# A change to a kernel

A Trainium2 kernel in Tile for eight cores. Each change is traced through the code before it is run; then its result is given, and at the end why.

## The inputs

From the reference program:

~~~python
D_MODEL = 1024
BATCH = 1
SEQ = 1024
DEPTH = 2
A_HEADS = 8
A_HEAD_DIM = 64
A_WIDTH = A_HEADS * A_HEAD_DIM
A_KV_RANK = 128
IDX_HEADS = 8
IDX_DIM = 64
TOPK_MAX = 256
Q_BLOCK = 128
POOL_WINDOWS = (2, 4, 8, 16)
POOL_WIDTH = D_MODEL - A_WIDTH
POOL_GROUP = POOL_WIDTH // len(POOL_WINDOWS)
EVEN_SPLITS = (A_WIDTH, A_WIDTH + A_KV_RANK, A_WIDTH + A_KV_RANK + IDX_HEADS * IDX_DIM, A_WIDTH + A_KV_RANK + IDX_HEADS * IDX_DIM + IDX_DIM, A_WIDTH + A_KV_RANK + IDX_HEADS * IDX_DIM + IDX_DIM + IDX_HEADS)
EVEN_IN = EVEN_SPLITS[-1] + POOL_WIDTH
C_HEADS = 8
C_HEAD_DIM = 128
C_WIDTH = C_HEADS * C_HEAD_DIM
CONV_WIDTH = 4
CHUNK = 64
ODD_SPLITS = (3 * C_WIDTH, 4 * C_WIDTH, 4 * C_WIDTH + C_HEADS)
ODD_IN = 4 * C_WIDTH + 2 * C_HEADS
D_FF = 4 * D_MODEL
N_EVEN = (DEPTH + 1) // 2
N_ODD = DEPTH // 2
ROPE_THETA = 10000.0
NORM_EPS = 1e-6
NEG_SCORE = -1e30
kernel_name = 'hybrid_dsa_pool_gdn_trunk'
~~~

The reference program's inputs, by name, type and shape, before any split over the cores:

~~~text
x: bfloat16 [1, 1024, 1024]
mix_norm: bfloat16 [2, 1024]
mlp_norm: bfloat16 [2, 1024]
w_ff1: bfloat16 [2, 1024, 4096]
w_ff2: bfloat16 [2, 4096, 1024]
ev_w_in: bfloat16 [1, 1024, 1736]
ev_kv_norm: bfloat16 [1, 128]
ev_w_uk: bfloat16 [1, 128, 64]
ev_w_uv: bfloat16 [1, 128, 64]
ev_pool_w: bfloat16 [1, 4, 128, 128]
ev_pool_scale: bfloat16 [1, 512]
ev_w_out: bfloat16 [1, 1024, 1024]
od_w_in: bfloat16 [1, 1024, 4112]
od_conv_w: bfloat16 [1, 4, 3072]
od_a_log: bfloat16 [1, 8]
od_dt_bias: bfloat16 [1, 8]
od_o_norm: bfloat16 [1, 128]
od_w_out: bfloat16 [1, 1024, 1024]
final_norm: bfloat16 [1024]
~~~

## The kernel

This version passes the check below. Parts that the changes do not touch are left out, as marked.

~~~python
from statistics import NormalDist
import numpy as np
import ml_dtypes
import concourse.bass as bass
from concourse import mybir
BF = mybir.dt.bfloat16
F = mybir.dt.float32
A = mybir.AluOpType
AF = mybir.ActivationFunctionType
X = mybir.AxisListType.X
ALL8 = [list(range(8))]
BIG = 1.0e30
# ... lines 13 to 15 left out
PIECES = ((0, 1), (2, 3), (4, 5), (6,), (7,))
PIECE = {b: (q, i) for q, p in enumerate(PIECES) for i, b in enumerate(p)}
def input_shard_spec():
    return {}
def _tables():
    pos = np.arange(1024)
    inv = (10000.0 ** (-np.arange(0, 64, 2, dtype=np.float32) / 64)).astype(np.float32)
    ang = pos[:, None].astype(np.float32) * inv[None, :]
    ta = np.zeros((1024, 96), np.float32)
    ta[:, 0:32] = np.cos(ang)
    ta[:, 32:64] = np.sin(ang)
    ta[:, 64] = pos
    q = np.array([NormalDist().inv_cdf(1.0 - 256.0 / (p + 1)) if p > 256 else -3.0 for p in pos])
    ta[:, 67] = np.clip(q, -3.0, 3.0)
    ta[:, 65] = np.where(pos < 256, -0.5 * BIG, 3.0e38)
    ta[:, 66] = np.where(pos < 256, 0.0, 1.0)
    pt = np.zeros((8, 144, 4, 128), np.float32)
    for c in range(8):
        t = c * 128 + np.arange(128)[None, :]
        s = c * 128 + np.arange(-16, 128)[:, None]
        for g, w in enumerate((2, 4, 8, 16)):
            m = ((s <= t) & (s > t - w) & (s >= 0)) / np.minimum(t + 1, w) - (s == t)
            pt[c, 0:128, g] = m[16:]
# ... lines 39 to 44 stand in the diff
    cb[:, 3] = np.where(i[None, :] >= i[:, None], 0.0, -BIG)
    cb[:, 4] = np.where(((i[:, None] % 2 == 0) & (i[None, :] == i[:, None] + 1)) | (i[:, None] == i[None, :]), -1.0, 0.0)
    s = 2
    for lv in range(6):
        same = (i[:, None] // (2 * s)) == (i[None, :] // (2 * s))
# ... lines 50 to 58 stand in the diff
def kernel(tc, ins, outs):
    nc = tc.nc
    V, S, G, T, D = nc.vector, nc.scalar, nc.gpsimd, nc.tensor, nc.sync
# ... lines 62 to 65 left out
    cf_d = nc.inline_tensor(cf_np, name="tab_cf")
    st_d = nc.inline_tensor(st_np, name="tab_st")
    pid = D.partition_id()
    def after(inst, dep):
        tc.add_manual_dep(inst.ins, dep.ins.name, mybir.DependencyInfo(mybir.DependencyClass.Sync, mybir.DependencyReason.DATA), reason="gate")
    def bc(ap, n):
        return ap.unsqueeze(2).broadcast_to([ap.shape[0], ap.shape[1], n])
    def mid(ap, n):
        return ap.unsqueeze(1).broadcast_to([ap.shape[0], n, ap.shape[1]])
    def blk(ap):
        return ap.rearrange("p (k t) -> p k t", t=128)
    def gather(dst, src):
        with tc.collective(replica_groups=ALL8, shared_outs=[dst], sems=1) as cc:
            (recv,) = cc.sems
            cc.remote_dma_broadcast_einops(dst, src, remote_sem=recv, repeat="R p f -> S p R f")
            cc.wait_inc(recv, 16, acquire=[dst])
    order = tc.manual_schedule(engines={mybir.EngineType.Activation, mybir.EngineType.Pool})
    with order, tc.sbuf_pool(name="cst", bufs=1) as cst, tc.sbuf_pool(name="ring", bufs=1) as ring, tc.psum_pool(name="ps", bufs=1) as ps:
        def pA(name):
            return ps.tile([128, 1024], F, name=name, tag="A", bufs=2)
        def pB(name, dt=F):
            return ps.tile([128, 512], F, name=name, tag="B", bufs=4) if dt is F else ps.tile([128, 1024], BF, name=name, tag="B", bufs=4)
        gate = [None]
        def wchunk(name, dmas):
            t = ring.tile([128, 4096], BF, name=name, tag="w", bufs=RING)
            for o, i in dmas(t[:]):
                d = D.dma_start(out=o, in_=i)
# ... lines 93 to 96 left out
        def full(src):
            return lambda t: [(t.rearrange("p (k c) -> p k c", k=4), src.rearrange("(k p) c -> p k c", p=128))]
        def cols(src):
            return lambda t: [(t.rearrange("p (k c) -> p k c", k=8), src.rearrange("(k p) c -> p k c", p=128))]
        def quart(src):
            return lambda t: [(t.rearrange("p (k c) -> p k c", k=16), src.rearrange("(k p) c -> p k c", p=128))]
        def table(name):
            S.preload_act_table_set(name)
        LNEXP, SILU, EXPT = "natural_log_exp_and_others", "silu_and_others", "exp_and_others"
        table(LNEXP)
        epst = cst.tile([128, 1], F, name="epst")
        V.memset(epst[:], 1e-6)
        def rpow(out, in_, p, scale=1.0):
            S.activation(out=out, in_=in_, func=AF.Ln, bias=epst[0:out.shape[0], :], scale=scale)
            S.activation(out=out, in_=out, func=AF.Exp, scale=p)
# ... lines 112 to 118 stand in the diff
        vecs = cst.tile([128, 64], F, name="vecs")
        crow = cst.tile([12, 128], BF, name="crow")
        cvw = cst.tile([128, 12], F, name="cvw")
        hg = cst.tile([128, 8, 128], BF, name="hg")
        wh = cst.tile([128, 8, 4, 128], BF, name="wh")
        wba = cst.tile([128, 8, 2], BF, name="wba")
# ... lines 125 to 131 stand in the diff
            return [wchunk("w2_%d_%d" % (l, c), quart(ins["w_ff2"][l, (c % 2) * 2048:(c % 2 + 1) * 2048, (c // 2) * 256:(c // 2 + 1) * 256])) for c in range(8)]
        def pH(name):
            return [pB(name + "0"), pB(name + "1")]
        def reg(hp, co):
            return hp[co % 2][:, (co // 2) * 128:(co // 2 + 1) * 128]
        def wout(hp, yT, wo, ks, first, last, co):
            for j, k in enumerate(ks):
                T.matmul(reg(hp, co), lhsT=wo[k // 4][:, (k % 4) * 1024 + co * 128:(k % 4) * 1024 + (co + 1) * 128], rhs=yT[:, k, :], start=(first and j == 0), stop=(last and j == len(ks) - 1), skip_group_check=True)
        def evac_h(hp, co, l):
            if l == 0:
                V.tensor_copy(out=hT[:, co, :], in_=reg(hp, co))
            else:
                V.tensor_tensor(out=hT[:, co, :], in0=reg(hp, co), in1=hT[:, co, :], op=A.add)
            S.activation(out=hg[:, co, :], in_=hT[:, co, :], func=AF.Copy, scale=vecs[:, 16 + 8 * l + co:17 + 8 * l + co])
        def mlp(l, w1, w2, pool, done):
# ... lines 147 to 150 left out
            for c in range(8):
# ... lines 152 to 158 left out
                if c == 1:
# ... lines 160 to 162 left out
                    V.tensor_scalar(out=r2[:], in0=rp[:, 0:128], scalar1=1.0 / 1024, scalar2=1e-6, op0=A.mult, op1=A.add)
                    V.reciprocal(out=r2[:], in_=r2[:])
            for q in range(4):
                for u in range(2):
                    mo = pA("mo")
# ... lines 168 to 172 left out
                    V.tensor_tensor(out=hT[:, co, :], in0=hT[:, co, :], in1=t[:], op=A.add)
                    done(co)
        with tc.sbuf_pool(name="att", bufs=1) as at:
# ... lines 176 to 185 left out
            S.dma_start(out=cb[:, 0, :], in_=cb_d[:, 0:128])
            D.dma_start(out=x0[:], in_=ins["x"][0, bass.ds(pid * 128, 128), :])
            D.dma_start(out=wA[:, :, 0:128], in_=winr[:, :, 512:640])
# ... lines 189 to 195 stand in the diff
            D.dma_start(out=rows[37:38, :], in_=ins["od_o_norm"][:, :])
            D.dma_start(out=rows[38:46, :], in_=ins["final_norm"][:].rearrange("(k p) -> k p", p=128))
            D.dma_start(out=wk2[:, 0:64], in_=ins["ev_w_uk"][0])
            D.dma_start(out=wk2[:, 64:128], in_=ins["ev_w_uv"][0])
            wQ = wchunk("wQ", cols(win[:, 0:512]))
            D.dma_start(out=st[:], in_=st_d[:, :])
            cmask = at.tile([128, 1040], F, name="cmask", tag="f32t")
            G.iota(cmask[:, 0:1024], pattern=[[1, 1024]], base=0, channel_multiplier=0, allow_small_or_imprecise_dtypes=True)
            G.tensor_scalar(out=cmask[:, 0:1024], in0=cmask[:, 0:1024], scalar1=tab[:, 64:65], scalar2=-BIG, op0=A.is_gt, op1=A.mult)
# ... lines 205 to 211 left out
            T.transpose(vp0[:, 0:16], rows[0:16, :], ident[0:16, 0:16])
            V.tensor_copy(out=g0[:], in_=vp0[:, 0:16])
            for k in range(8):
                T.transpose(tp[:, k * 128:(k + 1) * 128], x0[:, k * 128:(k + 1) * 128], ident)
            for j in range(4):
                T.matmul(wps[:], lhsT=x0[:, 0:128], rhs=x0[:, 0:512], start=True, stop=True)
            tpv = blk(tp[:])
            xg = at.tile([128, 8, 128], F, name="xg", tag="f32s", bufs=3)
            hnT = at.tile([128, 2, 8, 128], BF, name="hnT")
            for hf in range(2):
                sl = slice(hf * 4, hf * 4 + 4)
                V.tensor_tensor(out=xg[:, sl, :], in0=tpv[:, sl, :], in1=bc(g0[:, sl], 128), op=A.mult)
                S.copy(out=hnT[:, 0, sl, :], in_=xg[:, sl, :])
            for hf in range(2):
                sl = slice(hf * 4, hf * 4 + 4)
                V.tensor_tensor(out=hnT[:, 1, sl, :], in0=xg[:, sl, :], in1=hnT[:, 0, sl, :], op=A.subtract)
# ... lines 228 to 298 left out
            def heads_rope(pp, eng):
# ... lines 300 to 303 left out
                eng.tensor_copy(out=hl[:, 0, :, 1, :], in_=hl[:, 0, :, 0, :])
                eng.tensor_tensor(out=hl[:, 1, :, 0, :], in0=qr[:], in1=hl[:, 0, :, 0, :], op=A.subtract)
                eng.tensor_copy(out=hl[:, 1, :, 1, :], in_=hl[:, 1, :, 0, :])
                return hl
            def heads_T(hl, name, eng):
                qT = at.tile([128, 2, 8, 128], BF, name=name + "T")
                for z in range(2):
                    qps = pB(name + "tp", BF)
                    for hh in range(8):
                        T.transpose(qps[:, hh * 128:(hh + 1) * 128], hl[:, z, hh, :, :].rearrange("p a d -> p (a d)"), ident)
                    if z == 0 or eng is not V:
# ... lines 315 to 327 left out
            gate[0] = G.tensor_copy(out=gt[:], in_=ev2[:, 0, 0:1])
            qiT = heads_T(qi_hl, "qi", V)
            S.activation(out=pqs[:], in_=pq[:, 0:512], func=AF.Copy, scale=rstd[:])
            wU = wchunk("wU", cols(win[:, 1224:1736]))
            D.dma_start(out=xh[:], in_=ins["x"][0].rearrange("(a b) c -> a b c", b=16)[bass.ds((pid * 8 + 63) & 63, 1), :, :].rearrange("a b c -> (a b) c"))
            D.dma_start(out=pt[:].rearrange("p g t -> p (g t)"), in_=pt_d[bass.ds(pid, 1), 0:128, :].rearrange("a p f -> (a p) f"))
# ... lines 334 to 340 stand in the diff
            odw = ins["od_w_in"][0].rearrange("(k p) c -> p k c", p=128)
            for c in (1, 2, 0, 3):
                D.dma_start(out=wh[:, :, c, :], in_=odw[:, :, bass.ds(pid * 128 + c * 1024, 128)])
            for c in range(2):
                D.dma_start(out=wba[:, :, c:c + 1], in_=odw[:, :, bass.ds(pid + 4096 + 8 * c, 1)])
            D.dma_start(out=hs2[:, 0:1], in_=ins["od_a_log"][0:1, bass.ds(pid, 1)].broadcast_to([128, 1]))
            D.dma_start(out=hs2[:, 1:2], in_=ins["od_dt_bias"][0:1, bass.ds(pid, 1)].broadcast_to([128, 1]))
            w1a = load_w1(0)
            acc = at.tile([128, 1024], F, name="acc")
            for hh in range(8):
                sp = [pB("sp0"), pB("sp1")] if hh % 3 == 2 else pA("sp")
# ... lines 352 to 360 left out
                if hh == 4:
                    q_hl = heads_rope(pqs[:], G)
                if hh == 0:
                    V.tensor_scalar(out=acc[:], in0=rel[:], scalar1=wi[:, 0:1], scalar2=None, op0=A.mult)
                else:
                    V.scalar_tensor_tensor(out=acc[:], in0=rel[:], scalar=wi[:, hh:hh + 1], in1=acc[:], op0=A.mult, op1=A.add)
            s2 = at.tile([128, 1], F, name="s2")
            sqj = at.tile([128, 256], BF, name="sqj")
            S.activation(out=sqj[:], in_=acc[:, 0:256], func=AF.Square, scale=1.0 / 16, accum_out=s2[:])
# ... lines 370 to 486 left out
            def pair(j, yps, last):
# ... lines 488 to 491 left out
                T.transpose(ytp[:, 0:128], ya[:].rearrange("p a d -> p (a d)"), ident)
# ... lines 493 to 507 left out
        with tc.sbuf_pool(name="gdn", bufs=1) as gd:
            hs = gd.tile([128, 2], F, name="hs")
            dg = gd.tile([128, 12, 128], BF, name="dg")
            for j in range(12):
                G.tensor_scalar(out=dg[:, j, :], in0=ident, scalar1=cvw[:, j:j + 1], scalar2=None, op0=A.mult)
            zz = [[gd.tile([128, 4, 128], BF, name="zz%d_%d" % (lv, g)) for g in range(2)] for lv in range(6)]
            for lv in range(6):
                for g in range(2):
                    G.tensor_copy(out=zz[lv][g][:], in_=mid(ident, 4))
            evf = [gd.tile([128, 8, 64 * len(p_)], F, name="evh%d" % q) for q, p_ in enumerate(PIECES)]
            snf = [gd.tile([128, 64 * len(p_)], F, name="snd%d" % q) for q, p_ in enumerate(PIECES)]
            evh = [e[:].bitcast(BF) for e in evf]
            snd = [e[:].bitcast(BF) for e in snf]
            rsn = gd.tile([128, 129], F, name="rsn")
# ... lines 522 to 531 stand in the diff
                    if co == 0:
                        stn.append(pB("stn"))
                    T.matmul(stn[0][:, 0:128], lhsT=ones, rhs=sqn[:, co, :], start=(co == 0), stop=(co == 7), skip_group_check=True)
                    T.matmul(stn[0][:, 128:129], lhsT=sqn[:, co, :], rhs=ones[:, 0:1], start=False, stop=(co == 7), skip_group_check=True)
                def send(dst, src, i):
                    cc[0].remote_dma_broadcast_einops(dst, src, remote_sem=cc[0].sems[i], repeat="R p f -> S p R f")
                def done0(co):
                    q, i = PIECE[co]
                    S.activation(out=snd[q][:, i * 128:(i + 1) * 128], in_=hT[:, co, :], func=AF.Copy, scale=vecs[:, 8 + co:9 + co])
                    V.tensor_tensor(out=sqn[:, co, :], in0=hT[:, co, :], in1=hT[:, co, :], op=A.mult)
                    if not cc:
                        cc.append(col.__enter__())
                    if i == len(PIECES[q]) - 1:
                        send(evf[q][:], snf[q][:], q)
# ... lines 546 to 555 stand in the diff
            G.tensor_copy(out=hs[:], in_=hs2[:])
            gt2 = gd.tile([128, 1], F, name="gt2")
# ... lines 558 to 568 stand in the diff
                xp = [g2.tile([128, 1028], BF, name="xp%d" % c) for c in range(3)]
                for c in range(3):
                    G.memset(xp[c][:, 0:3], 0.0)
                def pj(c, n):
                    return kp_[n][:] if c == 1 else vqp[c][:, n * 512:(n + 1) * 512]
                def proj(c, ks, ns=(0, 1)):
                    for n in ns:
                        for k in ks:
                            T.matmul(pj(c, n), lhsT=wh[:, k, c, :], rhs=hnt(k, 4 * n, 4 * n + 4), start=(k == 0), stop=(k == 7))
                def proj_ba(ks):
                    for k in ks:
                        for n in range(8):
                            T.matmul(bap[:, 2 * n:2 * n + 2], lhsT=hnt(k, n, n + 1).rearrange("p a t -> p (a t)"), rhs=wba[:, k, :], start=(k == 0 and n == 0), stop=(k == 7), skip_group_check=True)
                def evac_p(c, n):
                    V.tensor_tensor(out=blk(xp[c][:, 3 + 512 * n:515 + 512 * n]), in0=blk(pj(c, n)), in1=rb[:, 4 * n:4 * n + 4, :], op=A.mult)
                qsT = g2.tile([128, 1024], BF, name="qsT")
                ksT = [g2.tile([128, 512], BF, name="ksT%d" % g) for g in range(2)]
                vs = g2.tile([128, 1024], BF, name="vs")
# ... lines 587 to 602 stand in the diff
                V.tensor_scalar(out=ba[:, 1, :], in0=ba[:, 1, :], scalar1=hs[:, 1:2], scalar2=None, op0=A.add)
                na = g2.tile([128, 2, 8], F, name="na")
                V.scalar_tensor_tensor(out=na[:], in0=ba[:], scalar=-1.0, in1=ba[:], op0=A.mult, op1=A.max)
                evac_p(1, 1)
                ea = g2.tile([128, 1], F, name="ea")
                S.activation(out=ea[:], in_=hs[:, 0:1], func=AF.Exp)
                S.activation(out=na[:], in_=na[:], func=AF.Exp, scale=-1.0)
                S.activation(out=na[:], in_=na[:], func=AF.Ln, bias=1.0)
# ... lines 611 to 619 stand in the diff
                    cpk = pB("cpk")
                    conv(1, cpk[:], n)
                    ek = g2.tile([128, 512], F, name="ek%d" % n)
# ... lines 623 to 638 stand in the diff
                xX = [g2.tile([128, 4, 128], BF, name="xX%d" % g) for g in range(2)]
                xT = [g2.tile([128, 4, 128], BF, name="xT%d" % g) for g in range(2)]
                d1p, kkp = [None, None], [None, None]
                ssk = pB("ssk")
                def pe_kk(g):
                    kkp[g] = pB("kkp")
                    for n in range(4):
                        s_ = slice(n * 128, (n + 1) * 128)
                        T.matmul(kkp[g][:, s_], lhsT=ksT[g][:, s_], rhs=ksT[g][:, s_], start=True, stop=True)
                def pe_ss(g):
# ... lines 649 to 672 stand in the diff
                    xp2 = pB("xp2", BF)
# ... lines 674 to 742 stand in the diff
                        T.transpose(ktm[:, n * 128:(n + 1) * 128], ksT[n // 4][:, (n % 4) * 128:(n % 4 + 1) * 128], ident)
# ... lines 744 to 759 stand in the diff
                            hold["v"] = pA("cpv")
                        cp = hold["v"]
                        for n in ns:
                            for j in range(4):
                                T.matmul(cp[:, n * 128:(n + 1) * 128], lhsT=xp[2][:, n * 128 + j:n * 128 + j + 128], rhs=dg[:, 8 + j, :], start=(j == 0), stop=(j == 3))
                    return f
                def act_v():
# ... lines 767 to 773 stand in the diff
                            hold["q"] = pA("cpq")
                        conv(0, hold["q"][:, n * 512:(n + 1) * 512], n, js)
                    return f
                def act_q(n):
                    h_ = slice(n * 512, (n + 1) * 512)
                    S.activation(out=qsT[:, h_], in_=hold["q"][:, h_], func=AF.Silu)
                    V.tensor_tensor(out=gq[:, 4 * n:4 * n + 4, 1, :], in0=blk(qsT[:, h_]), in1=blk(egb[:, h_]), op=A.mult)
                def dve_at(hf):
# ... lines 782 to 784 left out
                    V.tensor_tensor(out=kdat[:, 4 * hf:4 * hf + 4, 1, :], in0=blk(qkp[:]), in1=D2[:, 4 * hf:4 * hf + 4, :], op=A.mult)
                def z_pair(n):
                    zp = pA("zgp")
                    for u in range(2):
                        for k in range(8):
                            T.matmul(zp[:, u * 128:(u + 1) * 128], lhsT=hnt(k, n + u, n + u + 1).rearrange("p a t -> p (a t)"), rhs=wh[:, k, 3, :], start=(k == 0), stop=(k == 7))
# ... lines 791 to 804 stand in the diff
                        return ap.rearrange("p n (b u s) -> p (n b) u s", u=2, s=sz)[:, :, u, :]
                    def half1(ap, u):
                        return ap.rearrange("p (b u s) -> p b u s", u=2, s=sz)[:, :, u, :]
                    for g in range(2):
                        yp = pB("yp")
# ... lines 810 to 816 stand in the diff
                            nx = pB("nx")
                            for n in range(4):
                                T.matmul(nx[:, n * 64:(n + 1) * 64], lhsT=xT[g][:, n, :], rhs=half1(z_[:, n, :], 0), start=True, stop=True)
                            V.tensor_copy(out=half(xX[g][:], 0), in_=nx[:, 0:256].rearrange("p (m s) -> p m s", s=sz))
                        nt = pB("nt")
# ... lines 822 to 828 stand in the diff
                AQ = [g2.tile([128, 2, 2, 128], BF, name="AQ%d" % u) for u in range(4)]
                def prod_v(u):
                    vp = pB("vp")
                    for n in range(2):
# ... lines 833 to 839 stand in the diff
                            S.activation(out=dst, in_=src, func=AF.Copy, scale=sc)
                def prod_q(u):
                    mq = pB("mq")
                    for n in range(2):
                        m = 2 * u + n
                        s_ = slice(n * 256, (n + 1) * 256)
                        T.matmul(mq[:, s_], lhsT=ident, rhs=gq[:, m, :, :].rearrange("p a d -> p (a d)"), start=True, stop=False)
                        T.matmul(mq[:, s_], lhsT=vkc[u][:, n, 1, :], rhs=kdat[:, m, :, :].rearrange("p a d -> p (a d)"), start=False, stop=True)
                    dst = AQ[u][:].rearrange("p n a d -> p (n a d)")
                    if u % 2 == 0:
                        V.tensor_copy(out=dst, in_=mq[:])
# ... lines 851 to 870 stand in the diff
                St = [None]
                oss = g2.tile([128, 8], F, name="oss")
                osq = g2.tile([128, 128], BF, name="osq", bufs=2)
                og = g2.tile([128, 8, 128], BF, name="og")
                fo = g2.tile([128, 8], F, name="fo")
                ob = g2.tile([128, 8, 128], BF, name="ob")
                ops_ = []
                def square_o(n):
                    S.activation(out=osq[:], in_=ops_[n], func=AF.Square, accum_out=oss[:, n:n + 1])
                    V.tensor_tensor(out=og[:, n, :], in0=ops_[n], in1=zs[:, n, :], op=A.mult)
                for n in range(8):
                    at_, kd_ = kdat[:, n, 1, :], kdat[:, n, 0, :]
                    val = vkc[n // 2][:, n % 2, 0, :]
# ... lines 884 to 896 left out
                        T.matmul(o_, lhsT=Qn, rhs=St[n][:], start=False, stop=True)
                    ops_.append(o_)
# ... lines 899 to 915 stand in the diff
                    cc.remote_dma_broadcast_einops(oal[:], ob[:], remote_sem=recv, rearrange="R P S F -> S P R F")
                    cc.wait_inc(recv, 16, acquire=[oal[:]])
                wrm = pA("wrm")
                for j in range(18):
                    T.matmul(wrm[:, 0:512], lhsT=ident, rhs=ksT[0][:], start=True, stop=True)
                oT = g2.tile([128, 8, 128], BF, name="oT")
                for hf in range(2):
                    otp = pB("otp", BF)
                    for k in range(4):
                        T.transpose(otp[:, k * 128:(k + 1) * 128], oal[:, 4 * hf + k, :], ident)
# ... lines 926 to 928 left out
                    else:
                        S.activation(out=o_, in_=otp[:, 0:512], func=AF.Copy, scale=vecs[:, 37:38])
                hp = pH("hp2")
                for co in range(8):
                    wout(hp, oT, wo2, tuple(range(8)), True, True, co)
# ... lines 934 to 940 stand in the diff
            yal = [e[:].bitcast(BF) for e in yaf]
            ysd = [e[:].bitcast(BF) for e in ysf]
# ... lines 943 to 945 left out
            col = tc.collective(replica_groups=ALL8, shared_outs=[e[:] for e in yaf], sems=len(PIECES))
            cc = []
            def tail(co):
                q, i = PIECE[co]
                if co == 0:
                    fin["st"] = pB("stf")
                    cc.append(col.__enter__())
                ftp = pB("ftp")
                T.transpose(ftp[:, 0:128], fin[co][:], identF)
                T.matmul(fin["st"][:, 0:1], lhsT=sqf[:, co, :], rhs=ones[:, 0:1], start=(co == 0), stop=(co == 7))
                V.tensor_copy(out=ysd[q][:, i * 128:(i + 1) * 128], in_=ftp[:, 0:128])
                if co == 7:
                    rpow(ysf[q][:, 64:65], fin["st"][:, 0:1], -0.5, scale=1.0 / 1024)
                if i == len(PIECES[q]) - 1:
                    cc[0].remote_dma_broadcast_einops(yaf[q][:], ysf[q][:], remote_sem=cc[0].sems[q], repeat="R p f -> S p R f")
                if co == 7:
                    for q in range(len(PIECES)):
# ... lines 963 to 968 stand in the diff
                if co > 0:
                    tail(co - 1)
# ... lines 971 to 973 left out
            for r in range(8):
                sc = yaf[-1][:, r, 64:65]
                for q, p_ in enumerate(PIECES):
                    o_, i_ = yo[:, r, p_[0] * 128:(p_[-1] + 1) * 128], yal[q][:, r, 0:128 * len(p_)]
                    if r in (2, 5):
                        S.activation(out=o_, in_=i_, func=AF.Copy, scale=sc)
                    else:
                        V.tensor_scalar(out=o_, in0=i_, scalar1=sc, scalar2=None, op0=A.mult)
                D.dma_start(out=outs[0][0, r * 128:(r + 1) * 128, :], in_=yo[:, r, :])
~~~

## The check

Each version is built for the chip and then run in the instruction-level simulator with its race detector on. The run must end, and the outputs must be finite and agree with the reference within bounds. A version can fail by a data race, a semaphore race, a deadlock, NaN or inf, wrong values, a read of memory that it has not written, or a refusal by the build. The simulator fills memory that was never written with NaN and refuses most reads of bytes that still belong to an earlier tile. Tile gives a tile its slot at its first write; tiles of one tag take their slots in the order in which the code first writes them, while other ready work may be reordered; a deadlock over slots is found when the kernel is built.

## Change 1, to the kernel above

~~~diff
--- before.py
+++ after.py
@@ -39,6 +39,7 @@
             pt[c, 128:144, g] = m[:16]
     i = np.arange(128)
     cb = np.zeros((128, 12, 128), np.float32)
+    cb[:, 11] = np.where(i[:, None] <= i[None, :], 1.0, 0.0)
     cb[:, 0] = np.eye(128)
     cb[:, 1] = 1.0
     cb[:, 2] = np.where(i[None, :] > i[:, None], 0.0, -BIG)
@@ -50,9 +51,7 @@
         low = ((i[:, None] // s) % 2 == 1) & ((i[None, :] // s) % 2 == 0)
         cb[:, 5 + lv] = np.where((same & low) | (i[:, None] == i[None, :]), -1.0, 0.0)
         s *= 2
-    cf = np.zeros((128, 256), np.float32)
-    cf[:, 0:128] = np.eye(128)
-    cf[:, 128:256] = np.where(i[:, None] <= i[None, :], 1.0, 0.0)
+    cf = np.eye(128, dtype=np.float32)
     steps = np.broadcast_to((4.0 * 0.5 ** np.arange(NITER + 1)).astype(np.float32)[None, :], (128, NITER + 1)).copy()
     b = ml_dtypes.bfloat16
     return ta, pt.reshape(8, 144, 512).astype(b), cb.reshape(128, 1536).astype(b), cf, steps
@@ -112,7 +111,7 @@
         hT = cst.tile([128, 8, 128], F, name="hT")
         tab = cst.tile([128, 96], F, name="tab")
         cb = cst.tile([128, 12, 128], BF, name="cb")
-        cf = cst.tile([128, 256], F, name="cf")
+        cf = cst.tile([128, 128], F, name="cf")
         st = cst.tile([128, NITER + 1], F, name="st")
         rows = cst.tile([64, 128], BF, name="rows")
         g0 = cst.tile([128, 16], F, name="g0")
@@ -125,7 +124,8 @@
         hs2 = cst.tile([128, 2], BF, name="hs2")
         ident = cb[:, 0, :]
         ones = cb[:, 1, :]
-        identF = cf[:, 0:128]
+        tri = cb[:, 11, :]
+        identF = cf[:]
         def load_w1(l):
             return [wchunk("w1_%d_%d" % (l, c), cols(ins["w_ff1"][l, :, c * 512:(c + 1) * 512])) for c in range(8)]
         def load_w2(l):
@@ -189,7 +189,7 @@
             D.dma_start(out=wA[:, :, 128:200], in_=winr[:, :, 1152:1224])
             D.dma_start(out=tab[:], in_=ta_d[bass.ds(pid * 128, 128), :])
             wQI = wchunk("wQI", cols(win[:, 640:1152]))
-            S.dma_start(out=cf[:, 0:128], in_=cf_d[:, 0:128])
+            S.dma_start(out=cf[:], in_=cf_d[:, :])
             D.dma_start(out=rows[16:32, :], in_=ins["mlp_norm"][:, :].rearrange("l (k p) -> (l k) p", p=128))
             D.dma_start(out=rows[32:36, :], in_=ins["ev_pool_scale"][0].rearrange("(k p) -> k p", p=128))
             D.dma_start(out=rows[36:37, :], in_=ins["ev_kv_norm"][:, :])
@@ -334,7 +334,6 @@
             D.dma_start(out=ph[:].rearrange("p g t -> p (g t)"), in_=pt_d[bass.ds(pid, 1), 128:144, :].rearrange("a p f -> (a p) f"))
             D.dma_start(out=pw[:], in_=ins["ev_pool_w"][0].rearrange("g c d -> c g d"))
             D.dma_start(out=cb[:, 1:12, :].rearrange("p a b -> p (a b)"), in_=cb_d[:, 128:1536])
-            D.dma_start(out=cf[:, 128:256], in_=cf_d[:, 128:256])
             for c in range(3):
                 D.dma_start(out=crow[4 * c:4 * c + 4, :], in_=ins["od_conv_w"][0, :, bass.ds(pid * 128 + c * 1024, 128)])
             wo = [wchunk("wo%d" % j, full(ins["ev_w_out"][0, j * 512:(j + 1) * 512, :])) for j in range(2)]
@@ -522,10 +521,18 @@
             rev = gd.tile([128, 8, 129], F, name="rev")
             rb = rev[:, :, 0:128]
             rc = rev[:, :, 128]
+            def hnt(k, r0, r1_):
+                q, i = PIECE[k]
+                return evh[q][:, r0:r1_, i * 128:(i + 1) * 128]
+            def proj_k(ks, ns=(0, 1)):
+                for n in ns:
+                    for k in ks:
+                        T.matmul(kp_[n][:], lhsT=wh[:, k, 1, :], rhs=hnt(k, 4 * n, 4 * n + 4), start=(k == 0), stop=(k == 7))
             with tc.sbuf_pool(name="mlp0", bufs=1) as mp:
                 w2a = load_w2(0)
                 sqn = mp.tile([128, 8, 128], BF, name="sqn")
                 stn = []
+                kp_ = []
                 col = tc.collective(replica_groups=ALL8, shared_outs=[e[:] for e in evf] + [rev[:]], sems=len(PIECES) + 1)
                 cc = []
                 def stat(co):
@@ -546,10 +553,13 @@
                     if co > 0:
                         stat(co - 1)
                     if co == 7:
+                        kp_.extend([pB("kp0"), pB("kp1")])
+                        cc[0].wait_inc(cc[0].sems[0], 16, acquire=[evf[0][:]])
+                        proj_k((0, 1))
                         stat(7)
                         rpow(rsn[:], stn[0][:, 0:129], -0.5, scale=1.0 / 1024)
                         send(rev[:], rsn[:], len(PIECES))
-                        for q, e in enumerate(evf + [rev]):
+                        for q, e in list(enumerate(evf + [rev]))[1:]:
                             cc[0].wait_inc(cc[0].sems[q], 16, acquire=[e[:]])
                         col.__exit__(None, None, None)
                 mlp(0, w1a, w2a, mp, done0)
@@ -558,11 +568,7 @@
             gate[0] = G.tensor_copy(out=gt2[:], in_=rev[:, 0, 0:1])
             wo2 = [wchunk("wp%d" % j, full(ins["od_w_out"][0, j * 512:(j + 1) * 512, :])) for j in range(2)]
             w1b = load_w1(1)
-            def hnt(k, r0, r1_):
-                q, i = PIECE[k]
-                return evh[q][:, r0:r1_, i * 128:(i + 1) * 128]
             with tc.sbuf_pool(name="gdn2", bufs=1) as g2, tc.manual_schedule(engines={mybir.EngineType.PE}):
-                kp_ = [pB("kp0"), pB("kp1")]
                 bap = pB("bap")
                 gcp = pA("gcp")
                 vqp = {2: pA("vp_")}
@@ -587,16 +593,12 @@
                 def conv(c, out, n, js=(0, 1, 2, 3)):
                     for j in js:
                         T.matmul(out, lhsT=dg[:, 4 * c + j, :], rhs=xp[c][:, n * 512 + j:n * 512 + j + 512], start=(j == 0), stop=(j == 3))
-                proj(1, (0, 1))
-                proj(1, (2, 3))
-                proj(2, (0, 1))
-                proj(2, (2, 3))
-                proj(1, (4, 5))
+                proj_k((2, 3))
+                proj_k((4, 5))
                 proj_ba(range(6))
-                proj(2, (4, 5))
-                proj(1, (6, 7), (0,))
-                proj(1, (6, 7), (1,))
+                proj_k((6, 7), (0,))
                 proj_ba((6, 7))
+                proj_k((6, 7), (1,))
                 evac_p(1, 0)
                 ba = g2.tile([128, 2, 8], F, name="ba")
                 V.tensor_tensor(out=ba[:].rearrange("p c n -> p n c"), in0=bap[:, 0:16].rearrange("p (n c) -> p n c", c=2), in1=bc(rc, 2), op=A.mult)
@@ -611,9 +613,11 @@
                 gl = g2.tile([128, 8], F, name="gl")
                 V.scalar_tensor_tensor(out=gl[:], in0=ba[:, 1, :], scalar=0.0, in1=na[:, 1, :], op0=A.max, op1=A.add)
                 V.tensor_scalar(out=gl[:], in0=gl[:], scalar1=ea[:], scalar2=-1.0, op0=A.mult, op1=A.mult)
+                glh = g2.tile([128, 2, 8], BF, name="glh")
+                V.tensor_copy(out=glh[:, 0, :], in_=gl[:])
+                V.tensor_tensor(out=glh[:, 1, :], in0=gl[:], in1=glh[:, 0, :], op=A.subtract)
                 lnb = g2.tile([128, 8], F, name="lnb")
                 V.scalar_tensor_tensor(out=lnb[:], in0=ba[:, 0, :], scalar=0.0, in1=na[:, 0, :], op0=A.min, op1=A.subtract)
-                proj(2, (6, 7))
                 table(EXPT)
                 sqk = g2.tile([128, 1024], BF, name="sqk")
                 for n in range(2):
@@ -623,16 +627,17 @@
                     S.activation(out=ek[:], in_=cpk[:], func=AF.Tanh, scale=0.5)
                     V.scalar_tensor_tensor(out=ksT[n][:], in0=ek[:], scalar=1.0, in1=cpk[:], op0=A.add, op1=A.mult)
                     V.tensor_tensor(out=sqk[:, n * 512:(n + 1) * 512], in0=ksT[n][:], in1=ksT[n][:], op=A.mult)
-                T.matmul(gcp[:, 0:8], lhsT=cf[:, 128:256], rhs=gl[:], start=True, stop=True)
+                beta = g2.tile([128, 8], F, name="beta")
+                S.activation(out=beta[:], in_=lnb[:], func=AF.Exp)
+                for z in range(2):
+                    T.matmul(gcp[:, 0:8], lhsT=tri, rhs=glh[:, z, :], start=(z == 0), stop=(z == 1))
                 gc = g2.tile([128, 8], F, name="gc")
                 V.tensor_copy(out=gc[:], in_=gcp[:, 0:8])
                 ngc = g2.tile([128, 8], F, name="ngc")
                 V.tensor_scalar(out=ngc[:], in0=gc[:], scalar1=-1.0, scalar2=None, op0=A.mult)
-                v1 = g2.tile([128, 8], F, name="v1")
-                V.tensor_tensor(out=v1[:], in0=gc[:], in1=lnb[:], op=A.add)
-                vqp[0] = pA("qp_")
                 sqq = g2.tile([128, 1024], BF, name="sqq")
                 ks2 = g2.tile([128, 8], F, name="ks2")
+                rib = g2.tile([128, 8], F, name="rib")
                 ri = g2.tile([128, 8], F, name="ri")
                 D1 = [g2.tile([128, 4, 128], BF, name="D1_%d" % g) for g in range(2)]
                 LT = [g2.tile([128, 4, 128], BF, name="LT%d" % g) for g in range(2)]
@@ -649,24 +654,30 @@
                     for n in range(4):
                         m = 4 * g + n
                         T.matmul(ssk[:, m:m + 1], lhsT=sqk[:, m * 128:(m + 1) * 128], rhs=ones[:, 0:1], start=True, stop=True, skip_group_check=True)
+                def pe_gp(gp):
+                    for n in range(8):
+                        for z in range(2):
+                            T.matmul(gp[:, n * 128:(n + 1) * 128], lhsT=glh[:, z, n:n + 1].broadcast_to([128, 128]), rhs=tri, start=(n % 4 == 0 and z == 0), stop=(z == 1), skip_group_check=True)
                 def inv_k(g):
                     h_ = slice(4 * g, 4 * g + 4)
                     V.tensor_scalar(out=ks2[:, h_], in0=ssk[:, h_], scalar1=4e-6, scalar2=None, op0=A.add)
                     V.reciprocal(out=ri[:, h_], in_=ks2[:, h_])
-                def pe_mask(g):
+                    V.tensor_tensor(out=rib[:, h_], in0=ri[:, h_], in1=beta[:, h_], op=A.mult)
+                def row_sums(out, n, m, stop):
+                    for z in range(2):
+                        T.matmul(out[:, n * 128:(n + 1) * 128], lhsT=glh[:, z, m:m + 1].broadcast_to([128, 128]), rhs=tri, start=False, stop=(stop and z == 1), skip_group_check=True)
+                def pe_decay(g):
                     d1p[g] = pB("d1p")
                     for n in range(4):
                         T.matmul(d1p[g][:, n * 128:(n + 1) * 128], lhsT=ident, rhs=cb[:, 2, :], start=(n == 0), stop=False, skip_group_check=True)
-                def pe_decay(g):
                     for n in range(4):
-                        m = 4 * g + n
-                        T.matmul(d1p[g][:, n * 128:(n + 1) * 128], lhsT=v1[:, m:m + 1].broadcast_to([128, 128]), rhs=identF, start=False, stop=True, skip_group_check=True)
+                        row_sums(d1p[g], n, 4 * g + n, True)
                 def exp_d1(g):
                     for n in range(4):
                         S.activation(out=D1[g][:, n, :], in_=d1p[g][:, n * 128:(n + 1) * 128], func=AF.Exp, bias=ngc[:, 4 * g + n:4 * g + n + 1])
                 def system(g):
                     for n in range(4):
-                        V.scalar_tensor_tensor(out=LT[g][:, n, :], in0=kkp[g][:, n * 128:(n + 1) * 128], scalar=ri[:, 4 * g + n:4 * g + n + 1], in1=D1[g][:, n, :], op0=A.mult, op1=A.mult)
+                        V.scalar_tensor_tensor(out=LT[g][:, n, :], in0=kkp[g][:, n * 128:(n + 1) * 128], scalar=rib[:, 4 * g + n:4 * g + n + 1], in1=D1[g][:, n, :], op0=A.mult, op1=A.mult)
                     V.tensor_tensor(out=LT[g][:], in0=LT[g][:], in1=mid(ident, 4), op=A.subtract)
                     V.tensor_tensor(out=xT[g][:], in0=LT[g][:], in1=mid(cb[:, 4, :], 4), op=A.mult)
                 def base(g):
@@ -674,69 +685,65 @@
                     for n in range(4):
                         T.transpose(xp2[:, n * 128:(n + 1) * 128], xT[g][:, n, :], ident)
                     V.tensor_copy(out=xX[g][:].rearrange("p n t -> p (n t)"), in_=xp2[:, 0:512])
-                pe_mask(0)
+                proj(2, (0,))
                 pe_decay(0)
-                proj(0, (0,))
                 exp_d1(0)
                 pe_ss(0)
                 inv_k(0)
-                pe_mask(1)
+                pe_kk(0)
                 pe_decay(1)
                 exp_d1(1)
-                pe_kk(0)
                 system(0)
                 pe_ss(1)
                 inv_k(1)
-                proj(0, (1,))
                 pe_kk(1)
-                proj(0, (2,))
+                gp = pA("gp")
+                pe_gp(gp)
                 base(0)
                 system(1)
-                proj(0, (3,))
+                proj(2, (1,))
                 base(1)
-                proj(0, (4,))
-                evac_p(2, 0)
-                evac_p(2, 1)
-                pw_ = g2.tile([128, 16], F, name="pw_")
+                proj(2, (2,))
+                pw_ = g2.tile([128, 8], F, name="pw_")
                 G.memset(pw_[:, 0:8], 0.5)
-                G.memset(pw_[:, 8:16], -0.5)
                 D2 = g2.tile([128, 8, 128], BF, name="D2")
                 egb = g2.tile([128, 1024], BF, name="egb")
                 gls = g2.tile([128, 8], F, name="gls")
                 el = g2.tile([128, 8], F, name="el")
                 egl = g2.tile([128, 8], F, name="egl")
                 fb = g2.tile([128, 8], F, name="fb")
-                beta = g2.tile([128, 8], F, name="beta")
                 vk = g2.tile([128, 8, 2, 128], BF, name="vk")
                 kdat = g2.tile([128, 8, 2, 128], BF, name="kdat")
                 gq = g2.tile([128, 8, 2, 128], BF, name="gq")
                 kn = g2.tile([128, 8, 128], BF, name="kn")
                 zs = g2.tile([128, 8, 128], BF, name="zs")
                 hold = {}
-                def q_proj(k):
+                def v_proj(*ks):
                     def f():
-                        proj(0, (k,))
-                        if k == 7:
+                        proj(2, ks)
+                        if 7 in ks:
+                            evac_p(2, 0)
+                            evac_p(2, 1)
+                    return f
+                def q_proj(*ks):
+                    def f():
+                        if 0 in ks:
+                            vqp[0] = pA("qp_")
+                        proj(0, ks)
+                        if 7 in ks:
                             evac_p(0, 0)
                             evac_p(0, 1)
                     return f
-                def pe_gp():
-                    gp = hold["gp"] = pA("gp")
-                    for n in range(8):
-                        T.matmul(gp[:, n * 128:(n + 1) * 128], lhsT=gc[:, n:n + 1].broadcast_to([128, 128]), rhs=identF, start=(n % 4 == 0), stop=True, skip_group_check=True)
-                    V.tensor_copy(out=gls[:], in_=blk(gp[:])[:, :, 127])
-                    V.tensor_tensor(out=el[:], in0=gls[:], in1=gc[:], op=A.subtract)
-                    S.activation(out=fb[:], in_=v1[:], func=AF.Exp)
-                    S.activation(out=beta[:], in_=lnb[:], func=AF.Exp)
-                    G.tensor_scalar(out=fb[:], in0=fb[:], scalar1=-1.0, scalar2=None, op0=A.mult)
-                    G.tensor_tensor(out=ks2[:], in0=ks2[:], in1=pw_[:, 0:8], op=A.pow)
-                    G.tensor_tensor(out=beta[:], in0=beta[:], in1=ks2[:], op=A.mult)
+                V.tensor_copy(out=gls[:], in_=blk(gp[:])[:, :, 127])
+                V.tensor_tensor(out=el[:], in0=gls[:], in1=gc[:], op=A.subtract)
+                S.activation(out=fb[:], in_=gc[:], func=AF.Exp)
+                G.tensor_scalar(out=fb[:], in0=fb[:], scalar1=-1.0, scalar2=None, op0=A.mult)
                 def act_small():
                     S.activation(out=el[:], in_=el[:], func=AF.Exp)
                     S.activation(out=egl[:], in_=gls[:], func=AF.Exp)
-                    for n in range(2):
-                        S.activation(out=egb[:, n * 512:(n + 1) * 512], in_=hold["gp"][:, n * 512:(n + 1) * 512], func=AF.Exp)
                     G.tensor_tensor(out=gq[:, :, 0, :], in0=mid(ident, 8), in1=bc(egl[:], 128), op=A.mult)
+                def act_egb(n):
+                    S.activation(out=egb[:, n * 512:(n + 1) * 512], in_=gp[:, n * 512:(n + 1) * 512], func=AF.Exp)
                 def pe_kn():
                     ktm = pB("ktm", BF)
                     for n in range(8):
@@ -744,16 +751,9 @@
                     S.copy(out=kn[:].rearrange("p n t -> p (n t)"), in_=ktm[:])
                     G.tensor_tensor(out=vk[:, :, 1, :], in0=kn[:], in1=bc(fb[:], 128), op=A.mult)
                     G.tensor_tensor(out=kdat[:, :, 0, :], in0=kn[:], in1=bc(el[:], 128), op=A.mult)
-                def pe_gmask():
-                    for n in range(8):
-                        T.matmul(hold["gp"][:, n * 128:(n + 1) * 128], lhsT=ident, rhs=cb[:, 3, :], start=False, stop=True, skip_group_check=True)
-                def act_d2(ns):
-                    def f():
-                        for n in ns:
-                            S.activation(out=D2[:, n, :], in_=hold["gp"][:, n * 128:(n + 1) * 128], func=AF.Exp, bias=ngc[:, n:n + 1])
-                        if 7 in ns:
-                            table(SILU)
-                    return f
+                    G.tensor_tensor(out=ks2[:], in0=ks2[:], in1=pw_[:, 0:8], op=A.pow)
+                    for g in range(2):
+                        G.tensor_tensor(out=D2[:, 4 * g:4 * g + 4, :], in0=D1[g][:], in1=mid(ident, 4), op=A.add)
                 def pe_v(ns):
                     def f():
                         if 0 in ns:
@@ -767,7 +767,7 @@
                     for n in range(2):
                         S.activation(out=vs[:, n * 512:(n + 1) * 512], in_=hold["v"][:, n * 512:(n + 1) * 512], func=AF.Silu)
                         eng = V if n == 0 else G
-                        eng.tensor_tensor(out=vk[:, 4 * n:4 * n + 4, 0, :], in0=blk(vs[:, n * 512:(n + 1) * 512]), in1=bc(beta[:, 4 * n:4 * n + 4], 128), op=A.mult)
+                        eng.tensor_tensor(out=vk[:, 4 * n:4 * n + 4, 0, :], in0=blk(vs[:, n * 512:(n + 1) * 512]), in1=bc(ks2[:, 4 * n:4 * n + 4], 128), op=A.mult)
                 def pe_q(n, js):
                     def f():
                         if n == 0 and 0 in js:
@@ -791,14 +791,14 @@
                     for u in range(2):
                         S.activation(out=zs[:, n + u, :], in_=zp[:, u * 128:(u + 1) * 128], func=AF.Silu, scale=rc[:, n + u:n + u + 1])
                 fills = [
-                    (q_proj(5), q_proj(6)),
-                    (q_proj(7), pe_gp),
-                    (pe_kn, pe_v((0, 1))),
-                    (pe_v((2, 3)), pe_gmask),
-                    (pe_v((4, 5)), pe_v((6, 7))),
-                    (pe_q(0, (0, 1, 2, 3)), pe_q(1, (0, 1, 2, 3))),
+                    ((v_proj(3, 4),), (v_proj(5, 6),)),
+                    ((v_proj(7),), (pe_kn,)),
+                    ((q_proj(0, 1),), (q_proj(2, 3),)),
+                    ((q_proj(4, 5),), (q_proj(6, 7),)),
+                    ((pe_v((0, 1, 2, 3)),), (pe_v((4, 5, 6, 7)),)),
+                    ((pe_q(0, (0, 1, 2, 3)),), ()),
                 ]
-                ends = [None, act_small, None, act_d2((0, 1, 2, 3)), act_d2((4, 5, 6, 7)), act_v]
+                ends = [act_small, lambda: act_egb(0), lambda: act_egb(1), lambda: table(SILU), act_v, None]
                 for lv in range(6):
                     sz = 2 << lv
                     def half(ap, u):
@@ -810,7 +810,8 @@
                         for n in range(4):
                             T.matmul(yp[:, n * 64:(n + 1) * 64], lhsT=LT[g][:, n, :], rhs=half1(xX[g][:, n, :], 0), start=True, stop=True)
                         V.tensor_tensor(out=zz[lv][g][:].rearrange("p n (b u s) -> p n b u s", u=2, s=sz)[:, :, :, 0, :], in0=yp[:, 0:256].rearrange("p (n b s) -> p n b s", n=4, s=sz), in1=half1(cb[:, 5 + lv, :], 0).unsqueeze(1).broadcast_to([128, 4, 64 // sz, sz]), op=A.mult)
-                    fills[lv][0]()
+                    for f in fills[lv][0]:
+                        f()
                     for g in range(2):
                         z_ = zz[lv][g]
                         if lv < 5:
@@ -822,7 +823,8 @@
                         for n in range(4):
                             T.matmul(nt[:, n * 64:(n + 1) * 64], lhsT=z_[:, n, :], rhs=half1(xT[g][:, n, :], 1), start=True, stop=True)
                         S.copy(out=half(xT[g][:], 1), in_=nt[:, 0:256].rearrange("p (m s) -> p m s", s=sz))
-                    fills[lv][1]()
+                    for f in fills[lv][1]:
+                        f()
                     if ends[lv]:
                         ends[lv]()
                 vkc = [g2.tile([128, 2, 2, 128], BF, name="vkc%d" % u) for u in range(4)]
@@ -833,7 +835,7 @@
                         m = 2 * u + n
                         T.matmul(vp[:, n * 256:(n + 1) * 256], lhsT=xT[u // 2][:, m % 4, :], rhs=vk[:, m, :, :].rearrange("p a d -> p (a d)"), start=True, stop=True)
                     for n in range(2):
-                        dst, sc, src = vkc[u][:, n, :, :].rearrange("p a d -> p (a d)"), ri[:, 2 * u + n:2 * u + n + 1], vp[:, n * 256:(n + 1) * 256]
+                        dst, sc, src = vkc[u][:, n, :, :].rearrange("p a d -> p (a d)"), rib[:, 2 * u + n:2 * u + n + 1], vp[:, n * 256:(n + 1) * 256]
                         if u % 2 == 0:
                             V.tensor_scalar(out=dst, in0=src, scalar1=sc, scalar2=None, op0=A.mult)
                         else:
@@ -851,20 +853,21 @@
                     else:
                         S.copy(out=dst, in_=mq[:])
                 act_q(0)
+                pe_q(1, (0, 1, 2, 3))()
                 act_q(1)
-                z_pair(0)
                 prod_v(0)
                 prod_v(1)
                 dve_at(0)
                 prod_v(2)
                 prod_v(3)
+                z_pair(0)
                 dve_at(1)
-                z_pair(2)
                 prod_q(0)
                 prod_q(1)
-                z_pair(4)
+                z_pair(2)
                 prod_q(2)
                 prod_q(3)
+                z_pair(4)
                 for n in range(2):
                     G.tensor_tensor(out=sqq[:, n * 512:(n + 1) * 512], in0=qsT[:, n * 512:(n + 1) * 512], in1=qsT[:, n * 512:(n + 1) * 512], op=A.mult)
                 ssq = g2.tile([128, 8], F, name="ssq")
@@ -899,17 +902,18 @@
                     square_o(n)
                     if n == 0:
                         z_pair(6)
+                        table(LNEXP)
                     if n == 1:
                         nrq = pA("nrq")
                         for m in range(8):
                             T.matmul(nrq[:, m:m + 1], lhsT=sqq[:, m * 128:(m + 1) * 128], rhs=ones[:, 0:1], start=True, stop=True)
                         V.tensor_scalar(out=ssq[:], in0=nrq[:, 0:8], scalar1=1e-6, scalar2=128e-6, op0=A.add, op1=A.mult)
-                    if n in (5, 7):
-                        sl = slice(0, 6) if n == 5 else slice(6, 8)
-                        V.scalar_tensor_tensor(out=fo[:, sl], in0=oss[:, sl], scalar=1.0 / 128, in1=ssq[:, sl], op0=A.mult, op1=A.add)
-                        G.tensor_tensor(out=fo[:, sl], in0=fo[:, sl], in1=pw_[:, 8 + sl.start:8 + sl.stop], op=A.pow)
-                        for m in range(sl.start, sl.stop):
-                            V.tensor_scalar(out=ob[:, m, :], in0=og[:, m, :], scalar1=fo[:, m:m + 1], scalar2=None, op0=A.mult)
+                for sl in (slice(0, 6), slice(6, 8)):
+                    V.scalar_tensor_tensor(out=fo[:, sl], in0=oss[:, sl], scalar=1.0 / 128, in1=ssq[:, sl], op0=A.mult, op1=A.add)
+                    S.activation(out=fo[:, sl], in_=fo[:, sl], func=AF.Ln)
+                    S.activation(out=fo[:, sl], in_=fo[:, sl], func=AF.Exp, scale=-0.5)
+                for m in range(8):
+                    V.tensor_scalar(out=ob[:, m, :], in0=og[:, m, :], scalar1=fo[:, m:m + 1], scalar2=None, op0=A.mult)
                 oal = g2.tile([128, 8, 128], BF, name="oal")
                 with tc.collective(replica_groups=ALL8, shared_outs=[oal[:]], sems=1) as cc:
                     (recv,) = cc.sems
@@ -934,7 +938,6 @@
                     evac_h(hp, co, 1)
         with tc.sbuf_pool(name="mlp1", bufs=1) as mp:
             w2b = load_w2(1)
-            table(LNEXP)
             wid = [64 * len(p_) + (1 if 7 in p_ else 0) for p_ in PIECES]
             yaf = [mp.tile([128, 8, w_], F, name="yal%d" % q) for q, w_ in enumerate(wid)]
             ysf = [mp.tile([128, w_], F, name="ysd%d" % q) for q, w_ in enumerate(wid)]
@@ -963,6 +966,8 @@
                         cc[0].wait_inc(cc[0].sems[q], 16, acquire=[yaf[q][:]])
                     col.__exit__(None, None, None)
             def done1(co):
+                if co == 0:
+                    table(LNEXP)
                 fin[co] = mp.tile([128, 128], F, name="hfs", bufs=3)
                 S.activation(out=fin[co][:], in_=hT[:, co, :], func=AF.Copy, scale=vecs[:, 38 + co:39 + co])
                 S.activation(out=sqf[:, co, :], in_=hT[:, co, :], func=AF.Square)
~~~

### Trace

1. Hunks in order.
 - Tables: `cb[:, 11]` becomes an inclusive upper triangle; `cf` shrinks to a 128x128 fp32 identity, and its tile and load follow. The second `cf` DMA goes.
 - Names: `tri = cb[:, 11, :]`, `identF = cf[:]`.
 - MLP 0: `hnt` and `proj_k` are defined earlier. `kp0`/`kp1` (tag B) are created in `done0(7)`, with an early wait on semaphore 0; the wait loop starts at 1.
 - gdn2: projections are reordered. `glh` (bf16 hi/lo of `gl`), early `beta` and `rib` are new; `v1` goes; `D1` loses its beta factor.
 - `gp` (tag A) is formed from `glh` and `tri`; `D2` becomes `D1` plus identity; `fills`/`ends` are rewritten.
 - Tail: `fo` uses Ln/Exp on ScalarE; LNEXP loads move; `z_pair` calls move.

2. Tables. `cb[:, 5 + lv]` with lv 0..5 fills 5 to 10, so 11 was free and nothing later overwrites it. The load `cb[:, 1:12, :]` from `cb_d[:, 128:1536]` carries 11 x 128 columns, index 11 included. 0 and 1 are exact in bf16. The printed user of `cf[:, 128:256]`, the `gcp` matmul, now reads `tri`.

3. Early wait. Could cores wait for each other for ever? Piece 0 is blocks 0 and 1; `send(evf[0]...)` is issued in `done0(1)` with no receive before it. The wait on `sems[0]` comes in `done0(7)`, after pieces 0 to 4 are sent (the send line precedes `if co == 7`). Every core therefore sends piece 0 without needing a peer's later step, and the only send behind the wait is `rev`, which peers await after their own piece 0 wait. No cycle.

4. Semaphore counts. Semaphores 0 to 5 exist (`len(PIECES) + 1`). Semaphore 0 is waited once for 16; `list(enumerate(evf + [rev]))[1:]` waits 1 to 5 once each. No semaphore is waited twice or left out, and each in-flight piece keeps its own, as the Trainium skill's DMA page asks.

5. The read behind that wait: `proj_k((0, 1))` reads `evh[0]`, a bitcast of `evf[0]`, which `acquire=[evf[0][:]]` names. k=0 gives columns 0:128, k=1 gives 128:256; both belong to piece 0. `wh` is loaded in the even layer. A read inside the collective's scope is the unusual part, but the acquire orders it.

6. Tag B, 4 banks. At `done0(7)`: `stn`, `kp0`, `kp1` live. `stat(7)` opens no new tile, so `rpow` frees `stn`. Then `bap` is the fourth, and `cpk` 0 takes `stn`'s bank; `cpk` 1 takes one freed by `evac_p(1, 0)`, `evac_p(1, 1)` or the `ba` read. B users inside `mlp` are left out for c below the last phase; the printed last phase uses `pA("mo")`.

7. B later, in first-write order: `d1p0`, `ssk`, `kkp0`, `d1p1`: four banks. `kkp1` needs a fifth; `exp_d1(0)` has already been issued on ScalarE and needs only `d1p0` and `ngc`. `base(0)`'s `xp2` follows `exp_d1(1)`, `inv_k(1)` and `system(0)`, all earlier and independent of it. No deadlock.

8. Tag A, 2 slots. First writes: `gcp`, `vp_`, `gp`. `gp` needs `gcp` released by the `gc` copy, which precedes it. `qp_` (level 2, first fill) needs `vp_` released by `evac_p(2, ...)` in `v_proj(7)`, level 1. `cpv` (level 4) needs `gp`, whose last reader `act_egb(1)` stands at the end of level 2. `cpq` (level 5) needs `qp_`, evacuated at level 3. `z_pair(0)` takes `cpv`'s, read last by `act_v` at the end of level 4. All readers are issued earlier.

9. Accumulation flags. `kp_`: start only at k=0, then 1; (2,3), (4,5), (6,7) stop at 7, once per n. `vp_`: 0, 1, 2, (3,4), (5,6), 7; `qp_`: pairs 0 to 7. Complete. `pe_gp`: start at n=0 and n=4 with z=0, one per 2 KiB bank; n=1 z=0 meets clear bits and overwrites, z=1 adds. This follows the Trainium skill's PSUM rule about one `first_mm` per bank with disjoint columns. `pe_decay`: start at n=0 only, four masks overwrite, then `row_sums` with start False adds on set bits. Right.

10. Decay values. `gcp`: lhsT `tri`[s,t]=1 for s<=t, giving the cumulative sum, as the removed fp32 table did. `gp` row: sum over s of `gl`[s]·`tri`[s,t] = gc[t] on every partition. Hi plus lo keeps about 16 bits, so gc of magnitude 100 errs by near 1e-3. Small against bf16 results.

11. Does moving beta keep the solve? With r = ks2^-1/2 and B = beta, the old matrix was R^-1 L R, the new kk·r_s²·beta_s = (RB)^-1 L (RB). Then `rib`·X·(R^-1 v) = R²B·(RB)^-1·U = R·U, matching the old `ri`·X·(beta R^-1 v) = R·U. The key half: old RHS beta·e^gc·k, new `fb` = -exp(gc); R²B·(RB)^-1·(I+L)^-1·RB·e^gc·k = R·W, the same. `act_v` uses `ks2` after the pow (R^-1) and `prod_v` uses `rib`. Consistent.

12. Is `ks2` overwritten too early? The pow sits in `pe_kn`, level 1; `inv_k(0)` and `inv_k(1)` read it before in program order, and Tile tracks that WAR. `rib` needs `beta`, written after the `cpk` loop, before `inv_k(0)`.

13. `D2`: the old one was exp(gc_t − gc_s) for t>=s. `D1` is the strict part (`cb[:, 2]` masks the diagonal), and adding identity gives the unit diagonal. `D1` is not modified by `system`. Both operands are SBUF, legal on GpSimd.

14. Readiness: `el` is exponentiated in `act_small`, end of level 0; `kdat` reads it in `pe_kn`, level 1. `egb` halves are written by level 2, read in `act_q`. `pe_q(1, ...)()` runs before `act_q(1)` and reuses `hold["q"]`. `xp[2]` is evacuated at level 1, convolved at level 4.

15. Activation tables. Exp for `beta`, `D1`, `fb`, `el`, `egb` runs under EXPT. SILU is loaded at the end of level 3, before `act_v`. `z_pair(6)`'s Silu precedes `table(LNEXP)` in the same branch, and ScalarE is in program order. Ln and Exp of `fo` follow under LNEXP. The Ln argument is positive: `ssq` is at least 128e-12 and in practice far above.

16. `pw_` is now 8 columns, and the uses of 8:16 are gone with the GpSimd pow. `fo` slices 0:6 and 6:8 cover all eight. Lines 782-784 and 884-896 are left out, so their tiles are not judged. SBUF growth is two 32-byte tiles against removals.

17. Weighing: no fault is found. The riskiest new access is the read of `evf[0]` within the open collective, closed by `cc[0].wait_inc(cc[0].sems[0], 16, acquire=[evf[0][:]])`. Next is the beta rescaling, closed by step 11. The forecast is a pass.

Verdict before the run: it passes the check (chance of passing: 80 in 100).

### Result

The version passed the check.

## Why change 1 passed

A near version failed with a data race:

~~~text
concourse.bass_interp.WorkerRaceCondition: Worker process crashed during simulation: 1 (exit code 1)
Worker 1 raised bass_rust.RaceCondition: Multi-core race on evh0_1063: prior op issued by core 0, current op issued by core 0 (detected on core 0)
READ(evh0_1063) without proper synchronization with prior op WRITE(evh0_1063) that updates collective_2_88 to 2, but this READ only waited on collective_2_88 >= 0.
[cut]
~~~

From that version to this one:

~~~diff
--- before.py
+++ after.py
@@ -555,9 +555,10 @@
                     if co == 7:
                         kp_.extend([pB("kp0"), pB("kp1")])
+                        cc[0].wait_inc(cc[0].sems[0], 16, acquire=[evf[0][:]])
                         proj_k((0, 1))
                         stat(7)
                         rpow(rsn[:], stn[0][:, 0:129], -0.5, scale=1.0 / 1024)
                         send(rev[:], rsn[:], len(PIECES))
-                        for q, e in enumerate(evf + [rev]):
+                        for q, e in list(enumerate(evf + [rev]))[1:]:
                             cc[0].wait_inc(cc[0].sems[q], 16, acquire=[e[:]])
                         col.__exit__(None, None, None)
~~~

The riskiest place is the read of piece 0 moved into `done0(7)`: `proj_k((0, 1))` reads `evh[0]`, a bitcast of `evf[0]`, while the collective is still open. The line `cc[0].wait_inc(cc[0].sems[0], 16, acquire=[evf[0][:]])` stands just before it.

The deciding rule is a settled fact of the tools: `wait_inc`, as called here, itself holds no engine; it makes this core's later accesses to the buffers named in `acquire=` wait for the count. Its place ahead of the read is therefore everything. Eight senders add 2 each, giving the 16 it names.

The near version lacked that line. It declared the count only in the loop over `enumerate(evf + [rev])`, after `proj_k((0, 1))`. Its message fits: the `READ(evh0_1063)` "only waited on collective_2_88 >= 0", against a `WRITE` that raises it "to 2", one sender's share. The matmuls of `proj_k((0, 1))` are the only reads of `evh[0]` written ahead of that loop, so the reader is one of them.

The loop's `[1:]` keeps semaphore 0 from being announced twice. Pieces 1 to 4 and `rev` are declared in that loop, ahead of their readers in code order: the later projections in the `gdn2` pool for the pieces, the `gt2` copy, `evac_p`, the `ba` product and `z_pair`'s Silu for `rev`.

On a chip. No chip run of this version is shown, and a pass in the simulator leaves that open.

The trace in hindsight. The forecast was right. Step 5 decided it: the read of `evh[0]` is ordered by the acquire of `evf[0]`, which the near run's message confirms.

Step 3 treats the line as a wait that the send of `rev` stands behind: `wait_inc` executes nothing and itself holds back no send. The send of `rev` can be held only indirectly, if the matmuls of `stat(7)` queue on TensorE behind the `proj_k` matmuls that wait for the count. Its conclusion stands, since piece 0 is sent in `done0(1)`, before any dependent read.

The recounts hold: six semaphores each announced once, four B banks, two A slots, and one start per bank in `gp`. The rescaling in step 11 also recomputes, R²B·(RB)^-1·U being R·U. The pass settles the doubts about slots and numerics for the build and the simulator; nothing shown says whether the simulator follows which activation table is loaded. Step 6 left MLP lines unseen, and step 16 left 782-784 and 884-896 unjudged.

To carry over. When a read of a gathered buffer is moved ahead of the collective's closing waits, check that a `wait_inc` naming that buffer in `acquire=` precedes the read in code order, and that the later loop does not announce the same count again.
